# A change to a kernel

A Trainium2 kernel in Tile. Each change is traced through the code before it is run; then its result is given, and at the end why.

## The inputs

From the reference program:

~~~python
D_MODEL = 1024
BATCH = 1
SEQ = 2048
DEPTH = 1
GRID_W = 64
CTX_LEN = 256
D_MIX = D_MODEL
D_ATTN = D_MIX // 2
D_POOL = D_MIX - D_ATTN
MLA_HEADS = 4
QK_NOPE_DIM = 128
QK_ROPE_DIM = 64
QK_HEAD_DIM = QK_NOPE_DIM + QK_ROPE_DIM
V_HEAD_DIM = D_ATTN // MLA_HEADS
Q_LORA_RANK = 256
KV_LORA_RANK = 128
ROPE_AXIS_DIM = QK_ROPE_DIM // 2
ROPE_BASE = 10000.0
POOL_WINDOWS = (2, 4, 8, 16)
POOL_GROUPS = len(POOL_WINDOWS)
POOL_GROUP_DIM = D_POOL // POOL_GROUPS
Q_BLOCK = 128
NORM_EPS = 1e-6
OFF_CQ = 0
OFF_CKV = OFF_CQ + Q_LORA_RANK
OFF_KR = OFF_CKV + KV_LORA_RANK
OFF_GA = OFF_KR + QK_ROPE_DIM
OFF_PIN = OFF_GA + D_ATTN
OFF_GP = OFF_PIN + D_POOL
D_IN_PROJ = OFF_GP + D_POOL
kernel_name = "hymba_mla_pool_adaln_prefix"
_drawn_inputs = setup_inputs
def setup_inputs(seed: int = 0) -> dict:
    key = jax.random.key(seed)
    ks = jax.random.split(key, 20)
    f32 = jnp.float32
    nrm = lambda k, shape, s: jax.random.normal(k, shape, f32) * s
    return {
        "x": nrm(ks[0], (BATCH, SEQ, D_MODEL), 1.0),
        "c": nrm(ks[1], (BATCH, D_MODEL), 1.0),
        "ctx": nrm(ks[2], (BATCH, CTX_LEN, D_MODEL), 1.0),
        "c_ctx": nrm(ks[3], (D_MODEL,), 1.0),
        "w_mod": nrm(ks[4], (DEPTH, D_MODEL, 3 * D_MODEL), 0.5 * D_MODEL ** -0.5),
        "b_mod": nrm(ks[5], (DEPTH, 3 * D_MODEL), 0.02),
        "norm_g": 1.0 + nrm(ks[6], (DEPTH, D_MODEL), 0.1),
        "w_in": nrm(ks[7], (DEPTH, D_MODEL, D_IN_PROJ), D_MODEL ** -0.5),
        "q_lora_g": 1.0 + nrm(ks[8], (DEPTH, Q_LORA_RANK), 0.1),
        "w_uq": nrm(ks[9], (DEPTH, Q_LORA_RANK, MLA_HEADS * QK_HEAD_DIM), Q_LORA_RANK ** -0.5),
        "kv_lora_g": 1.0 + nrm(ks[10], (DEPTH, KV_LORA_RANK), 0.1),
        "w_ukv": nrm(ks[11], (DEPTH, KV_LORA_RANK, MLA_HEADS * (QK_NOPE_DIM + V_HEAD_DIM)), KV_LORA_RANK ** -0.5),
        "q_norm_g": 1.0 + nrm(ks[12], (DEPTH, QK_HEAD_DIM), 0.1),
        "k_norm_g": 1.0 + nrm(ks[13], (DEPTH, QK_HEAD_DIM), 0.1),
        "w_pool": nrm(ks[14], (DEPTH, POOL_GROUPS, POOL_GROUP_DIM, POOL_GROUP_DIM), POOL_GROUP_DIM ** -0.5),
        "pool_scale": 1.0 + nrm(ks[15], (DEPTH, D_POOL), 0.1),
        "w_out": nrm(ks[16], (DEPTH, D_MIX, D_MODEL), D_MIX ** -0.5),
    }
def setup_inputs(seed=0):
    import zlib
    import numpy as np
    out = dict(_drawn_inputs(seed))
    spreads = {}
    factors = {'ctx': 8.0,
     'c_ctx': 8.0,
     'b_mod': 5.518,
     'norm_g': 2.944,
     'q_lora_g': 8.0,
     'w_uq': 4.885,
     'kv_lora_g': 8.0,
     'q_norm_g': 8.0,
     'k_norm_g': 8.0,
     'pool_scale': 4.402}
    for name, (base, spread) in spreads.items():
        noise = np.random.default_rng([zlib.crc32(name.encode()), seed]).standard_normal(out[name].shape)
        drawn = base * np.exp(spread * noise) if base else spread * noise
        out[name] = __import__('jax').numpy.asarray(drawn.astype(out[name].dtype))
    for name, factor in factors.items():
        out[name] = (out[name] * factor).astype(out[name].dtype)
    return out
~~~

## The kernel

This version passes the check below.

~~~python
from contextlib import ExitStack
import concourse.bass as bass
import concourse.tile as tile
from concourse import mybir
from concourse.masks import make_identity
from concourse._compat import with_exitstack
F32 = mybir.dt.float32
F32R = mybir.dt.float32r
AF = mybir.ActivationFunctionType
ALU = mybir.AluOpType
AX = mybir.AxisListType
S, L, D = 2048, 256, 1024
KT = D // 128
H = 4
DN, DR, DV = 128, 64, 128
DQK = DN + DR
QR = 256
NTOK = 448
HB = 256
NKEY = L + S
NJ = NKEY // 128
EPS = 1e-6
SCALE = DQK ** -0.5
KW, VW = 768, 1152
CHUNKS = ((0, 512), (512, 512), (1024, 512), (1536, 512), (2048, 256))
G_A, G_PIN, G_P = 448, 960, 1472
@with_exitstack
def tile_hybrid_block(ctx: ExitStack, tc: tile.TileContext, x, c, cx, c_ctx, w_mod, b_mod, norm_g,
                      w_in, q_lora_g, w_uq, kv_lora_g, w_ukv, q_norm_g, k_norm_g, w_pool,
                      pool_scale, w_out, rope_t, edge_t, out):
    nc = tc.nc
    x, cx, out = x[0], cx[0], out[0]
    w_mod, w_in, w_uq, w_ukv, w_pool, w_out = (w[0] for w in (w_mod, w_in, w_uq, w_ukv, w_pool, w_out))
    b_mod, norm_g, q_lora_g, kv_lora_g = b_mod[0], norm_g[0], q_lora_g[0], kv_lora_g[0]
    q_norm_g, k_norm_g, pool_scale, c = q_norm_g[0], k_norm_g[0], pool_scale[0], c[0]
    cst = ctx.enter_context(tc.tile_pool(name="cst", bufs=1))
    sb = ctx.enter_context(tc.tile_pool(name="sb", bufs=1))
    sm = ctx.enter_context(tc.tile_pool(name="sm", bufs=3))
    ps = ctx.enter_context(tc.tile_pool(name="ps", bufs=1, space=bass.MemoryType.PSUM))
    dr = ctx.enter_context(tc.tile_pool(name="dr", bufs=1, space=bass.MemoryType.DRAM))
    BUFS = {"W": 5, "B": 8, "M": 6, "T": 10, "U": 5}
    PBUFS = {"A": 5, "X": 2, "O": 1}
    uid = [0]
    def nm(s):
        uid[0] += 1
        return f"{s}{uid[0]}"
    def st(tag, shape, dt=F32):
        return sb.tile([128] + list(shape), dt, tag=tag, bufs=BUFS[tag], name=nm(tag))
    def pt(tag, cols=512):
        return ps.tile([128, cols], F32, tag=tag, bufs=PBUFS[tag], name=nm("p" + tag))
    def small(n, tag):
        return sm.tile([128, n], F32, tag=tag, name=nm(tag))
    def split(src, hi, lo):
        nc.scalar.activation(out=hi, in_=src, func=AF.Copy)
        nc.vector.tensor_tensor(out=lo, in0=src, in1=hi.bitcast(F32), op=ALU.subtract)
    def rsqrt_mean(ssq, n, k, tag):
        t = small(k, tag + "m")
        nc.vector.tensor_scalar(out=t, in0=ssq, scalar1=1.0 / n, scalar2=EPS, op0=ALU.mult, op1=ALU.add)
        r = small(k, tag + "r")
        nc.gpsimd.tensor_tensor(out=r, in0=t, in1=nhalf[:, :k], op=ALU.pow)
        return r
    kd = dr.tile([H, 3, 128, 3, KW], F32, name="kd")
    vd = dr.tile([H, 2, 128, 2, VW], F32, name="vd")
    qd = dr.tile([H, 128, S], F32, name="qd")
    qrd = dr.tile([2, 128, S], F32, name="qrd")
    gad = dr.tile([H, 128, S], F32, name="gad")
    brd = dr.tile([2, H, 128, S], F32, name="brd")
    gated = dr.tile([D], F32, name="gated")
    rvd = dr.tile([16, 512], F32, name="rvd")
    ident = cst.tile([128, 128], F32, name="ident")
    make_identity(nc, ident)
    nhalf = cst.tile([128, 8], F32, name="nhalf")
    nc.vector.memset(nhalf, -0.5)
    junk = cst.tile([128, D], mybir.dt.bfloat16, name="junk")
    ones = cst.tile([128, 1], F32, name="ones")
    nc.vector.memset(ones, 1.0)
    def to_cols(vecs, name):
        rows = st("T", [128])
        n = 0
        for v in vecs:
            k = v.shape[0] // 128
            nc.sync.dma_start(out=rows[n:n + k, :], in_=v.rearrange("(a b) -> a b", b=128))
            n += k
        p = pt("X")
        nc.tensor.transpose(p[:, :n], rows[0:n, :], ident[0:n, 0:n])
        col = cst.tile([128, n], F32, name=name)
        nc.vector.tensor_copy(out=col, in_=p[:, :n])
        return col
    ccol = to_cols((c, c_ctx), "ccol")
    sc = cst.tile([128, 16], F32, name="sc")
    nc.scalar.activation(out=sc, in_=ccol, func=AF.Silu)
    half_src = {"c": (cx, 0)}
    for i in range(8):
        half_src[i] = (x, i * HB)
    xt = {}
    def load_x(hf):
        src, t0 = half_src[hf]
        t = st("B", [2, D])
        xt[hf] = t
        for k in range(2):
            nc.sync.dma_start(out=t[:, k], in_=src[t0 + k * 128:t0 + (k + 1) * 128, :])
            ssq = small(1, "xs")
            nc.scalar.activation(out=junk, in_=t[:, k], func=AF.Square, accum_out=ssq)
            r = rsqrt_mean(ssq, D, 1, "x")
            nc.vector.tensor_scalar(out=t[:, k], in0=t[:, k], scalar1=r, scalar2=None, op0=ALU.mult)
    scv = sc.rearrange("p (s k) -> p k s", k=KT)
    mcols = []
    for part in (1, 0):
        mp = [pt("A") for _ in range(2)]
        for k2 in range(KT // 2):
            wr = st("B", [2, D])
            nc.sync.dma_start(out=wr, in_=w_mod[k2 * 256:(k2 + 1) * 256, part * D:(part + 1) * D].rearrange("(k p) n -> p k n", p=128))
            for kk in range(2):
                k = 2 * k2 + kk
                for n in range(2):
                    nc.tensor.matmul(mp[n][0:2, :], lhsT=scv[:, k, :], rhs=wr[:, kk, n * 512:(n + 1) * 512],
                                     start=(k == 0), stop=(k == KT - 1))
        if part:
            load_x(0)
        mrow = st("M", [D])
        nc.scalar.copy(out=mrow[0:2, 0:512], in_=mp[0][0:2, :])
        nc.vector.tensor_copy(out=mrow[0:2, 512:1024], in_=mp[1][0:2, :])
        mc = pt("X")
        mcv = mc[:, 0:16].rearrange("p (k s) -> p k s", s=2)
        for k in range(KT):
            nc.tensor.transpose(mcv[:, k, :], mrow[0:2, k * 128:(k + 1) * 128], ident[0:2, 0:2])
        if part:
            col = to_cols((norm_g, b_mod, q_lora_g, kv_lora_g, q_norm_g[0:128], k_norm_g[0:128], pool_scale), "col")
            normc, bmc = col[:, 0:8], col[:, 8:32]
            qlc, kvlc, psc = col[:, 32:34], col[:, 34:35], col[:, 37:41]
        modc = cst.tile([128, KT, 2], F32, name=f"modc{part}")
        nc.vector.tensor_tensor(out=modc, in0=mcv, in1=bmc[:, part * 8:part * 8 + 8].unsqueeze(2).broadcast_to([128, KT, 2]),
                                op=ALU.add)
        mcols.append(modc)
    ac, shc = cst.tile([128, KT, 2], F32, name="ac"), mcols[1]
    nc.vector.scalar_tensor_tensor(out=ac, in0=mcols[0], scalar=1.0, in1=normc.unsqueeze(2).broadcast_to([128, KT, 2]),
                                   op0=ALU.add, op1=ALU.mult)
    FORDER = [(f, g) for g in range(H) for f in (G_PIN, G_P, G_A)]
    wq = []
    def load_w(n):
        f, g = FORDER[n % 12]
        raw = st("M", [KT, 128])
        nc.sync.dma_start(out=raw, in_=w_in[:, f + g * 128:f + (g + 1) * 128].rearrange("(k p) n -> p k n", p=128))
        w = st("B", [2, KT, 128], F32R)
        split(raw, w[:, 0], w[:, 1])
        wq.append(w)
    load_w(0)
    load_x(1)
    wth = [st("B", [2304], F32R) for _ in range(2)]
    wtl = st("W", [4608], F32R)
    wtok = [[w[:, 0:1792].rearrange("p (k n) -> p k n", k=4) for w in wth],
            [wtl[:, i * 1792:(i + 1) * 1792].rearrange("p (k n) -> p k n", k=4) for i in range(2)]]
    ukv = [[w[:, 1792:2304] for w in wth], [wtl[:, 3584 + i * 512:4096 + i * 512] for i in range(2)]]
    for kk in range(4):
        raw = st("M", [2, NTOK])
        nc.sync.dma_start(out=raw, in_=w_in[kk * 256:(kk + 1) * 256, 0:NTOK].rearrange("(k p) n -> p k n", p=128))
        k0 = kk % 2 * 2
        split(raw, wtok[0][kk // 2][:, k0:k0 + 2, :], wtok[1][kk // 2][:, k0:k0 + 2, :])
    uw_ = st("W", [4608], F32R)
    uq = [uw_[:, i * 1536:(i + 1) * 1536].rearrange("p (k n) -> p k n", k=2) for i in range(2)]
    wp_ = st("M", [2, H, 128], F32R)
    wph, wpl = wp_[:, 0], wp_[:, 1]
    raw = st("M", [H, 128])
    nc.sync.dma_start(out=raw, in_=w_pool.rearrange("g c d -> c g d"))
    split(raw, wph, wpl)
    raw = st("M", [H * 256])
    nc.sync.dma_start(out=raw, in_=w_ukv)
    nc.vector.tensor_scalar(out=raw, in0=raw, scalar1=kvlc, scalar2=None, op0=ALU.mult)
    for i in range(2):
        split(raw[:, i * 512:(i + 1) * 512], ukv[0][i], ukv[1][i])
    for k in range(2):
        raw = st("M", [H * DQK])
        nc.sync.dma_start(out=raw, in_=w_uq[k * 128:(k + 1) * 128, :])
        nc.vector.tensor_scalar(out=raw, in0=raw, scalar1=qlc[:, k:k + 1], scalar2=None, op0=ALU.mult)
        split(raw, uq[0][:, k, :], uq[1][:, k, :])
    gqk = cst.tile([128, 1], F32, name="gqk")
    nc.vector.tensor_tensor(out=gqk, in0=col[:, 35:36], in1=col[:, 36:37], op=ALU.mult)
    edge = cst.tile([128, 4, 16], F32, name="edge")
    nc.sync.dma_start(out=edge, in_=edge_t.partition_broadcast(128))
    gr = cst.tile([128, 2, 2, DR], F32, name="gr")
    for i, g in ((0, q_norm_g), (1, k_norm_g)):
        nc.sync.dma_start(out=gr[:, i, 0], in_=g[DN:].partition_broadcast(128))
        a, b = (gr[:, i, j].rearrange("p (a b c) -> p a b c", a=2, b=2) for j in range(2))
        for j in range(2):
            nc.vector.tensor_copy(out=b[:, :, j], in_=a[:, :, 1 - j])
    kg = gr[:, 1, 0]
    hT = {}
    def prod(hf):
        if hf not in xt:
            load_x(hf)
        t = xt.pop(hf)
        si = 1 if hf == "c" else 0
        hw = st("W", [2, KT, HB], F32R)
        hi, lo = hw[:, 0], hw[:, 1]
        hT[hf] = (hi, lo)
        for k2 in range(KT // 2):
            p = pt("X")
            pv = p.rearrange("p (k n) -> p k n", k=2)
            for kk in range(2):
                for k in range(2):
                    kt = k2 * 2 + kk
                    nc.tensor.transpose(pv[:, kk, k * 128:(k + 1) * 128], t[:, k, kt * 128:(kt + 1) * 128], ident)
            h = st("T", [2, HB])
            for kk in range(2):
                kt = k2 * 2 + kk
                nc.vector.tensor_scalar(out=h[:, kk, :], in0=pv[:, kk, :], scalar1=ac[:, kt, si:si + 1],
                                        scalar2=shc[:, kt, si:si + 1], op0=ALU.mult, op1=ALU.add)
            split(h, hi[:, k2 * 2:k2 * 2 + 2, :], lo[:, k2 * 2:k2 * 2 + 2, :])
            yield
    def tok(hf, k):
        hi, lo = hT[hf]
        is_c = hf == "c"
        c0 = QR if is_c else 0
        if not is_c:
            cs = st("U", [2, DR])
            nc.sync.dma_start(out=cs, in_=rope_t[hf * 2 + k])
            tab = st("U", [4, DR])
            nc.gpsimd.tensor_tensor(out=tab.rearrange("p (a b) d -> p a b d", a=2), in0=gr,
                                    in1=cs.unsqueeze(1).broadcast_to([128, 2, 2, DR]), op=ALU.mult)
        if True:
            j = k if is_c else 2 + hf * 2 + k
            t0 = 0 if is_c else hf * HB + k * 128
            ksl = slice(k * 128, (k + 1) * 128)
            p = pt("A")
            n = 0
            for kt in range(KT):
                wh, wl = (w[kt // 4][:, kt % 4, c0:NTOK] for w in wtok)
                for a, b in ((hi, wh), (hi, wl), (lo, wh)):
                    nc.tensor.matmul(p[:, c0:NTOK], lhsT=a[:, kt, ksl], rhs=b, start=(n == 0), stop=(n == 23))
                    n += 1
            u = st("T", [NTOK])
            nc.scalar.copy(out=u[:, c0:NTOK], in_=p[:, c0:NTOK])
            ssq = small(3, "us")
            for i, (a, b) in enumerate(((0, 256), (256, 384), (384, 448))):
                if i or not is_c:
                    nc.scalar.activation(out=junk[:, a:b], in_=u[:, a:b], func=AF.Square, accum_out=ssq[:, i:i + 1])
            rkv = rsqrt_mean(ssq[:, 1:2], 128, 1, "kv")
            nc.vector.tensor_scalar(out=u[:, 256:384], in0=u[:, 256:384], scalar1=rkv, scalar2=None, op0=ALU.mult)
            kr = sm.tile([128, DR], F32, tag="krp", bufs=2, name=nm("kr"))
            if is_c:
                nc.gpsimd.tensor_tensor(out=kr, in0=u[:, 384:448], in1=kg, op=ALU.mult)
            else:
                rq = rsqrt_mean(ssq[:, 0:1], QR, 1, "cq")
                nc.vector.tensor_scalar(out=u[:, 0:256], in0=u[:, 0:256], scalar1=rq, scalar2=None, op0=ALU.mult)
                kr2 = sm.tile([128, DR], F32, tag="krq", bufs=2, name=nm("kr2"))
                nc.gpsimd.tensor_tensor(out=kr, in0=u[:, 384:448], in1=tab[:, 2, :], op=ALU.mult)
                uv = u[:, 384:448].rearrange("p (a b c) -> p a b c", a=2, b=2)
                sv = tab[:, 3, :].rearrange("p (a b c) -> p a b c", a=2, b=2)
                kv2 = kr2.rearrange("p (a b c) -> p a b c", a=2, b=2)
                for b in range(2):
                    nc.gpsimd.tensor_tensor(out=kv2[:, :, b, :], in0=uv[:, :, 1 - b, :], in1=sv[:, :, b, :], op=ALU.mult)
                nc.gpsimd.tensor_tensor(out=kr, in0=kr, in1=kr2, op=ALU.add)
            yield
            first = 2 if is_c else 0
            tp = pt("X")
            for i in range(first, 3):
                nc.tensor.transpose(tp[:, i * 128:(i + 1) * 128], u[:, i * 128:(i + 1) * 128], ident)
            lh, ll = st("T", [3, 128], F32R), st("T", [3, 128], F32R)
            tv = tp[:, 0:384].rearrange("p (i n) -> p i n", i=3)
            split(tv[:, first:], lh[:, first:], ll[:, first:])
            yield
            kvp = [pt("A") for _ in range(2)]
            for b in range(2):
                for n, (a, w) in enumerate(((lh, 0), (lh, 1), (ll, 0))):
                    nc.tensor.matmul(kvp[b], lhsT=a[:, 2, :], rhs=ukv[w][b],
                                     start=(n == 0), stop=(n == 2))
            sk = small(H, "sk")
            vh, vl = st("T", [H, 128], F32R), st("T", [H, 128], F32R)
            kn = st("T", [H, 128])
            krs = st("U", [H, DR])
            for b in range(2):
                v4 = kvp[b].rearrange("p (h n) -> p h n", h=2)
                for i in range(2):
                    nc.scalar.activation(out=junk[:, 0:128], in_=v4[:, i, 0:128], func=AF.Square,
                                         accum_out=sk[:, 2 * b + i:2 * b + i + 1])
                split(v4[:, :, 128:256], vh[:, 2 * b:2 * b + 2, :], vl[:, 2 * b:2 * b + 2, :])
            nc.vector.tensor_scalar(out=sk, in0=sk, scalar1=ssq[:, 2:3], scalar2=None, op0=ALU.add)
            rk = rsqrt_mean(sk, DQK, H, "k")
            for b in range(2):
                v4 = kvp[b].rearrange("p (h n) -> p h n", h=2)
                nc.vector.tensor_tensor(out=kn[:, 2 * b:2 * b + 2, :], in0=v4[:, :, 0:128],
                                        in1=rk[:, 2 * b:2 * b + 2].unsqueeze(2).broadcast_to([128, 2, 128]),
                                        op=ALU.mult)
            nc.vector.tensor_tensor(out=krs, in0=kr.unsqueeze(1).broadcast_to([128, H, DR]),
                                    in1=rk.unsqueeze(2).broadcast_to([128, H, DR]), op=ALU.mult)
            kt_, ksl2 = j // 6, slice((j % 6) * 128, (j % 6 + 1) * 128)
            vt_, vsl = j // 9, slice((j % 9) * 128, (j % 9 + 1) * 128)
            nc.sync.dma_start(out=vd[:, vt_, :, 0, vsl].rearrange("h p n -> p h n"), in_=vh.bitcast(F32))
            nc.sync.dma_start(out=vd[:, vt_, :, 1, vsl].rearrange("h p n -> p h n"), in_=vl.bitcast(F32))
            if not is_c:
                qs = st("M", [H, DQK])
                qsf = qs.rearrange("p h n -> p (h n)")
                sqq = small(H, "sq")
                for b in range(2):
                    qp = pt("A")
                    n = 0
                    for i in range(2):
                        for a, w in ((lh, 0), (lh, 1), (ll, 0)):
                            nc.tensor.matmul(qp[:, 0:384], lhsT=a[:, i, :], rhs=uq[w][:, i, b * 384:(b + 1) * 384],
                                             start=(n == 0), stop=(n == 5))
                            n += 1
                    nc.scalar.copy(out=qsf[:, b * 384:(b + 1) * 384], in_=qp[:, 0:384])
                for h in range(H):
                    nc.scalar.activation(out=junk[:, 0:DQK], in_=qs[:, h, :], func=AF.Square, accum_out=sqq[:, h:h + 1])
                rq = rsqrt_mean(sqq, DQK, H, "q")
                nc.vector.tensor_tensor(out=qs, in0=qs, in1=rq.unsqueeze(2).broadcast_to([128, H, DQK]), op=ALU.mult)
                m1 = st("U", [H, DR])
                m2 = st("U", [H, DR])
                nc.gpsimd.tensor_tensor(out=m1, in0=qs[:, :, DN:], in1=tab[:, 0:1, :].broadcast_to([128, H, DR]),
                                        op=ALU.mult)
                for a in range(2):
                    for b in range(2):
                        o = a * 32 + b * 16
                        s = DN + a * 32 + (1 - b) * 16
                        nc.gpsimd.tensor_tensor(out=m2[:, :, o:o + 16], in0=qs[:, :, s:s + 16],
                                                in1=tab[:, 1:2, o:o + 16].broadcast_to([128, H, 16]), op=ALU.mult)
                nc.gpsimd.tensor_tensor(out=m1, in0=m1, in1=m2, op=ALU.add)
            yield
            tp = pt("X")
            for h in range(H):
                nc.tensor.transpose(tp[:, h * 128:(h + 1) * 128], kn[:, h, :], ident)
            kh, kl = st("T", [H, 128], F32R), st("T", [H, 128], F32R)
            khf, tpf = kh.rearrange("p h n -> p (h n)"), kl.rearrange("p h n -> p (h n)")
            nc.scalar.activation(out=khf, in_=tp, func=AF.Identity, scale=gqk)
            nc.vector.scalar_tensor_tensor(out=tpf, in0=tp, scalar=gqk, in1=khf.bitcast(F32),
                                           op0=ALU.mult, op1=ALU.subtract)
            nc.sync.dma_start(out=kd[:, kt_, :, 0, ksl2].rearrange("h p n -> p h n"), in_=kh.bitcast(F32))
            nc.sync.dma_start(out=kd[:, kt_, :, 1, ksl2].rearrange("h p n -> p h n"), in_=kl.bitcast(F32))
            tp = pt("X")
            for i in range(2):
                nc.tensor.transpose(tp[:, i * 128:(i + 1) * 128],
                                    krs[:, 2 * i:2 * i + 2, :].rearrange("p h n -> p (h n)"), ident)
            rh, rl = st("U", [2, 128], F32R), st("U", [2, 128], F32R)
            split(tp[:, 0:256].rearrange("p (i n) -> p i n", i=2), rh, rl)
            for b in range(2):
                for r, t in ((0, rh), (64, rl)):
                    nc.sync.dma_start(out=kd[b::2, kt_, r:r + 64, 2, ksl2].rearrange("h p n -> p h n"),
                                      in_=t[b * 64:(b + 1) * 64].bitcast(F32))
            if is_c:
                return
            tp = pt("X")
            for h in range(H):
                nc.tensor.transpose(tp[:, h * 128:(h + 1) * 128], qs[:, h, 0:DN], ident)
            qo = st("T", [H, 128])
            nc.scalar.copy(out=qo.rearrange("p h n -> p (h n)"), in_=tp)
            nc.sync.dma_start(out=qd[:, :, t0:t0 + 128].rearrange("h p n -> p h n"), in_=qo)
            tp = pt("X")
            for i in range(2):
                nc.tensor.transpose(tp[:, i * 128:(i + 1) * 128],
                                    m1[:, 2 * i:2 * i + 2, :].rearrange("p h n -> p (h n)"), ident)
            qro = st("U", [2, 128])
            nc.vector.tensor_copy(out=qro, in_=tp[:, 0:256].rearrange("p (i n) -> p i n", i=2))
            nc.sync.dma_start(out=qrd[:, :, t0:t0 + 128].rearrange("h p n -> p h n"), in_=qro)
    pinc = cst.tile([128, H, 16], F32, name="pinc")
    nc.vector.memset(pinc, 0.0)
    gpc = cst.tile([128, H, 8], F32, name="gpc")
    nc.vector.memset(gpc, 0.0)
    def feat_mm(n, halves, got):
        if n + 1 < 48:
            load_w(n + 1)
        w = wq.pop(0)
        p = pt("A")
        for i, hf in enumerate(halves):
            hi, lo = hT[hf]
            m = 0
            for kt in range(KT):
                for a, b in ((0, hi), (0, lo), (1, hi)):
                    nc.tensor.matmul(p[:, i * HB:(i + 1) * HB], lhsT=w[:, a, kt, :], rhs=b[:, kt, :],
                                     start=(m == 0), stop=(m == 23))
                    m += 1
            if i == 0:
                yield
        got.append(p)
    def feat(b):
        halves = (2 * b, 2 * b + 1)
        t0 = b * 512
        last = t0 + 512 == S
        o0 = max(t0 - 8, 0)
        o1 = S if last else t0 + 504
        a, e = o0 - t0 + 16, o1 - t0 + 16
        for g in range(H):
            got = []
            pin = st("T", [536])
            nc.gpsimd.tensor_copy(out=pin[:, 0:16], in_=pinc[:, g, :])
            yield from feat_mm(b * 12 + g * 3, halves, got)
            nc.scalar.copy(out=pin[:, 16:528], in_=got.pop())
            if last:
                nc.gpsimd.memset(pin[:, 528:536], 0.0)
            else:
                nc.gpsimd.tensor_copy(out=pinc[:, g, :], in_=pin[:, 512:528])
            rng = {g + 1: (a, e)}
            for m in range(g + 1, 1, -1):
                hh = 2 ** (m - 2)
                rng[m - 1] = (rng[m][0] - hh, rng[m][1] + hh)
            cur = pin
            for m in range(1, g + 2):
                lo_, hi_ = rng[m]
                nxt = st("T", [536])
                dl, dh = (1, 0) if m == 1 else (2 ** (m - 2), 2 ** (m - 2))
                nc.vector.tensor_tensor(out=nxt[:, lo_:hi_], in0=cur[:, lo_ - dl:hi_ - dl],
                                        in1=cur[:, lo_ + dh:hi_ + dh], op=ALU.add)
                cur = nxt
            if b == 0:
                nc.vector.tensor_tensor(out=cur[:, 16:24], in0=cur[:, 16:24], in1=edge[:, g, 0:8], op=ALU.mult)
            if last:
                nc.vector.tensor_tensor(out=cur[:, 520:528], in0=cur[:, 520:528], in1=edge[:, g, 8:16], op=ALU.mult)
            nc.vector.scalar_tensor_tensor(out=cur[:, a:e], in0=cur[:, a:e], scalar=1.0 / 2 ** (g + 1),
                                           in1=pin[:, a:e], op0=ALU.mult, op1=ALU.subtract)
            ph, pl = st("T", [536], F32R), st("T", [536], F32R)
            split(cur[:, a:e], ph[:, a:e], pl[:, a:e])
            yield
            gp = st("T", [520])
            nc.gpsimd.tensor_copy(out=gp[:, 0:8], in_=gpc[:, g, :])
            yield from feat_mm(b * 12 + g * 3 + 1, halves, got)
            nc.scalar.activation(out=gp[:, 8:520], in_=got.pop(), func=AF.Silu)
            if not last:
                nc.gpsimd.tensor_copy(out=gpc[:, g, :], in_=gp[:, 512:520])
            yield
            yield from feat_mm(b * 12 + g * 3 + 2, halves, got)
            ga = st("T", [512])
            nc.scalar.activation(out=ga, in_=got.pop(), func=AF.Silu)
            nc.sync.dma_start(out=gad[g, :, t0:t0 + 512], in_=ga)
            n0 = a
            while n0 < e:
                n1 = e if e - n0 <= 512 else n0 + 260
                pp = pt("O")
                for n, (w, r) in enumerate(((wph, ph), (wph, pl), (wpl, ph))):
                    nc.tensor.matmul(pp[:, 0:n1 - n0], lhsT=w[:, g, :], rhs=r[:, n0:n1],
                                     start=(n == 0), stop=(n == 2))
                bo = st("T", [512])
                nc.vector.scalar_tensor_tensor(out=bo[:, 0:n1 - n0], in0=pp[:, 0:n1 - n0], scalar=psc[:, g:g + 1],
                                               in1=gp[:, n0 - 8:n1 - 8], op0=ALU.mult, op1=ALU.mult)
                nc.sync.dma_start(out=brd[1, g, :, t0 + n0 - 16:t0 + n1 - 16], in_=bo[:, 0:n1 - n0])
                n0 = n1
            yield
    def gate_row():
        acc = st("M", [D])
        for k in range(KT):
            yield
            wr = st("M", [D])
            nc.sync.dma_start(out=wr, in_=w_mod[k * 128:(k + 1) * 128, 2 * D:3 * D])
            if k == 0:
                nc.vector.tensor_scalar(out=acc, in0=wr, scalar1=sc[:, 0:1], scalar2=None, op0=ALU.mult)
            else:
                nc.vector.scalar_tensor_tensor(out=acc, in0=wr, scalar=sc[:, k:k + 1], in1=acc,
                                               op0=ALU.mult, op1=ALU.add)
        yield
        g = st("M", [D])
        bm = st("M", [D])
        nc.sync.dma_start(out=bm[0:1, :], in_=b_mod[2 * D:3 * D].unsqueeze(0))
        for n in range(2):
            p = pt("X")
            nc.tensor.matmul(p[0:1, :], lhsT=ones, rhs=acc[:, n * 512:(n + 1) * 512], start=True, stop=True)
            nc.vector.tensor_tensor(out=g[0:1, n * 512:(n + 1) * 512], in0=p[0:1, :],
                                    in1=bm[0:1, n * 512:(n + 1) * 512], op=ALU.add)
        nc.sync.dma_start(out=gated.unsqueeze(0), in_=g[0:1, :])
    def run(*gens):
        for g in gens:
            for _ in g:
                pass
    def side(items):
        for it in items:
            if callable(it):
                it()
                yield
            else:
                yield from it()
    AT = (0, 1, 3, 5)
    KV_AT, ATT_AT, ATT_N = 76, 88, 3
    TOK_AT = dict(zip([(hf, k) for hf in (0, 1, "c", 2, 3, 4, 5, 6, 7) for k in range(2)],
                      (0, 4, 8, 12, 16, 20, 25, 30, 35, 40, 49, 54, 59, 64, 72, 75, 78, 81)))
    PROD_AT = {"c": (4, 2), 2: (20, 1), 4: (40, 2), 6: (64, 2)}
    GATE_AT = (30, 2)
    plan = {}
    for key, s0 in TOK_AT.items():
        g = tok(*key)
        for d in AT:
            plan.setdefault(s0 + d, []).insert(0, g)
    for hf, (s0, d) in PROD_AT.items():
        g = prod(hf)
        for i in range(4):
            plan.setdefault(s0 + d * i, []).append(g)
    g = gate_row()
    for i in range(10):
        plan.setdefault(GATE_AT[0] + GATE_AT[1] * i, []).append(g)
    K, V, qop = {}, {}, {}
    def load_k(h, tiles):
        for i in tiles:
            t = st("B", [3, KW], F32R)
            nc.sync.dma_start(out=t.bitcast(F32), in_=kd[h, i])
            K.setdefault(h, []).append(t)
    def load_v(h, tiles=(0, 1)):
        for i in tiles:
            t = st("B", [2, VW], F32R)
            nc.sync.dma_start(out=t.bitcast(F32), in_=vd[h, i])
            V.setdefault(h, []).append(t)
    qraw = {}
    def load_q(blk):
        h, qb = blk
        qn, qr = st("T", [512]), st("T", [512])
        rsl = slice(qb * 32, (qb + 1) * 32)
        nc.sync.dma_start(out=qn.rearrange("p (n r) -> p n r", n=16),
                          in_=qd[h].rearrange("p (n r) -> p n r", n=16)[:, :, rsl])
        r0 = (h % 2) * 64
        for i in range(2):
            nc.sync.dma_start(out=qr[i * 64:(i + 1) * 64, :].rearrange("p (n r) -> p n r", n=16),
                              in_=qrd[h // 2, r0:r0 + 64].rearrange("p (n r) -> p n r", n=16)[:, :, rsl])
        qraw[blk] = (qn, qr)
    def split_q(blk):
        h, qb = blk
        qn, qr = qraw.pop(blk)
        t = qslot[(h * 4 + qb) % 2]
        for a, raw in ((0, qn), (2, qr)):
            v = raw.rearrange("p (s n i r) -> p s i n r", s=2, n=4, i=2)
            tv = t.rearrange("p a (s i n r) -> p a s i n r", s=2, n=4, i=2)
            for s in range(2):
                split(v[:, s], tv[:, a, s], tv[:, a + 1, s])
        qop[blk] = t
    qslot, tbuf, pbuf = [], [], []
    blocks = [(h, qb) for h in range(H) for qb in range(4)]
    TP, RS = {}, {}
    def ksegs(c0, w):
        segs = []
        while w:
            i, o = divmod(c0, KW)
            n = min(w, KW - o)
            segs.append((i, o, n))
            c0, w = c0 + n, w - n
        return segs
    def scores(p, i):
        blk = blocks[p // 2]
        kt, q = K[blk[0]], qop[blk]
        q0 = (p % 2) * 256 + i * 128
        qs = slice(q0, q0 + 128)
        if i == 0:
            if p < 2:
                tbuf.append(st("W", [4, 2, NJ, 32]))
            TP[p] = tbuf[p % 2]
        mx = small(8, "mx")
        sp = []
        for n, (c0, w) in enumerate(CHUNKS):
            b = pt("A" if n < 4 else "X")
            s0 = 0
            for ki, o, sn in ksegs(c0, w):
                for m, (a, c) in enumerate(((0, 0), (0, 1), (1, 0), (2, 2), (3, 2))):
                    nc.tensor.matmul(b[:, s0:s0 + sn], lhsT=q[:, a, qs], rhs=kt[ki][:, c, o:o + sn],
                                     start=(m == 0), stop=(m == 4))
                s0 += sn
            nc.vector.reduce_max(mx[:, n:n + 1], b[:, :w], axis=AX.X)
            sp.append(b)
            if n < 4:
                yield
        ng = small(1, "nm")
        nc.vector.reduce_max(ng, mx[:, 0:5], axis=AX.X)
        nc.vector.tensor_scalar(out=ng, in0=ng, scalar1=-SCALE, scalar2=None, op0=ALU.mult)
        rs = small(5, f"rs{p % 2}{i}")
        for n, (c0, w) in enumerate(CHUNKS):
            e = st("T", [512])
            nc.scalar.activation(out=e[:, :w], in_=sp[n][:, :w], func=AF.Exp, bias=ng, scale=SCALE,
                                 accum_out=rs[:, n:n + 1])
            j0, j1 = c0 // 128, (c0 + w) // 128
            nc.vector.transpose(TP[p][:, :, i, j0:j1, :].rearrange("p q j b -> p j q b"),
                                e[:, :w].rearrange("p (j q b) -> p j q b", q=4, b=32))
        RS.setdefault(p // 2, []).append(rs)
        yield
    PT = {}
    def shuffle(p):
        src = TP.pop(p)
        if p < 2:
            pbuf.append(st("W", [4, 2, NJ, 32]))
        dst = pbuf[p % 2]
        for iq in range(4):
            for jq in range(4):
                nc.sync.dma_start(out=dst[32 * jq:32 * jq + 32, iq], in_=src[32 * iq:32 * iq + 32, jq])
        PT[p] = dst
    O = {}
    def pv(p):
        blk = blocks[p // 2]
        if p % 2 == 0:
            O[p // 2] = pt("O")
        o = O[p // 2][:, (p % 2) * 256:(p % 2) * 256 + 256]
        src = PT.pop(p).rearrange("p q i j b -> p (q i) j b")
        ts = []
        def halves(j2):
            t = st("M", [2, 2, 8, 32], F32R)
            s2 = src[:, :, 2 * j2:2 * j2 + 2, :].rearrange("p x j b -> p j x b")
            nc.scalar.activation(out=t[:, 0], in_=s2, func=AF.Copy)
            eng = nc.vector if j2 == 4 else nc.gpsimd
            eng.tensor_tensor(out=t[:, 1], in0=s2, in1=t[:, 0].bitcast(F32), op=ALU.subtract)
            ts.append(t)
        for j2 in range(NJ // 2):
            if j2 == 0:
                halves(0)
                halves(1)
            if j2 + 2 < NJ // 2:
                halves(j2 + 2)
            t = ts.pop(0)
            for jj in range(2):
                j = 2 * j2 + jj
                v = V[blk[0]][j // 9]
                vsl = slice((j % 9) * 128, (j % 9 + 1) * 128)
                for m, (a, c) in enumerate(((0, 0), (1, 0), (0, 1))):
                    nc.tensor.matmul(o, lhsT=v[:, a, vsl], rhs=t[:, c, jj], start=(j == 0 and m == 0),
                                     stop=(j == NJ - 1 and m == 2))
            yield
    def norm(n):
        h, qb = blocks[n]
        s4 = small(4, "s4")
        for i in range(4):
            nc.vector.reduce_sum(s4[:, i:i + 1], RS[n][i], axis=AX.X)
        nc.vector.reciprocal(out=s4, in_=s4)
        b = pt("X")
        nc.tensor.transpose(b[0:4, 0:128], s4, ident)
        rr = sm.tile([4, 128], F32, tag="rr", bufs=2, name=nm("rr"))
        nc.vector.tensor_copy(out=rr, in_=b[0:4, 0:128])
        nc.sync.dma_start(out=rvd[n].rearrange("(s n i r) -> s i n r", s=2, n=4, i=2)[0],
                          in_=rr[0:2].rearrange("i (n r) -> i n r", n=4))
        nc.sync.dma_start(out=rvd[n].rearrange("(s n i r) -> s i n r", s=2, n=4, i=2)[1],
                          in_=rr[2:4].rearrange("i (n r) -> i n r", n=4))
        rb = st("T", [512])
        nc.sync.dma_start(out=rb, in_=rvd[n].partition_broadcast(128))
        ga = st("T", [512])
        nc.sync.dma_start(out=ga, in_=gad[h, :, qb * 512:(qb + 1) * 512])
        nc.gpsimd.tensor_tensor(out=ga.rearrange("p (r n) -> p r n", n=16),
                                in0=ga.rearrange("p (r n) -> p r n", n=16),
                                in1=rb.rearrange("p (n r) -> p r n", n=16), op=ALU.mult)
        return ga
    def finish(n, gau):
        h, qb = blocks[n]
        br = st("T", [512])
        nc.vector.tensor_tensor(out=br.rearrange("p (r n) -> p r n", n=16),
                                in0=O.pop(n).rearrange("p (n r) -> p r n", n=16),
                                in1=gau.rearrange("p (r n) -> p r n", n=16), op=ALU.mult)
        nc.sync.dma_start(out=brd[0, h, :, qb * 512:(qb + 1) * 512], in_=br)
    wo = []
    def out_weights():
        for k2 in range(4):
            raw = st("B", [2, D])
            nc.sync.dma_start(out=raw, in_=w_out[k2 * 256:(k2 + 1) * 256, :].rearrange("(k p) n -> p k n", p=128))
            w = st("W", [2, 2, D], F32R)
            split(raw, w[:, 0], w[:, 1])
            wo.append(w)
    NP = 2 * len(blocks)
    def pv_all():
        for p in range(NP):
            if p % 2:
                gau = norm(p // 2)
            yield from pv(p)
            if p % 2:
                finish(p // 2, gau)
    LAG, PER = 22, 10
    pg = pv_all()
    def attn():
        done = 0
        for p in range(NP):
            if p % 2 == 0 and p // 2 + 1 < len(blocks):
                load_q(blocks[p // 2 + 1])
            gc = p * PER
            h = p // 8 + 1
            if h < H and p % 8 in (4, 5, 6):
                load_k(h, (p % 8 - 4,))
            for i in range(2):
                for _ in scores(p, i):
                    gc += 1
                    if gc % 20 == 15 and p // 2 + 1 < len(blocks):
                        split_q(blocks[p // 2 + 1])
                    while done < (gc - LAG) * 9 / PER:
                        next(pg)
                        done += 1
                    yield
            shuffle(p)
            if h < H and p % 8 == 7:
                load_v(h)
    run(prod(0), prod(1))
    load_x("c")
    load_x(2)
    at = attn()
    step = 0
    for b in range(4):
        if b:
            run(prod(2 * b + 1))
            if b < 3:
                load_x(2 * b + 2)
        for _ in feat(b):
            for g in plan.pop(step, ()):
                next(g, None)
            if step == KV_AT:
                load_k(0, (0, 1))
                load_v(0, (0,))
            if step == ATT_AT:
                load_k(0, (2,))
                load_q(blocks[0])
                load_v(0, (1,))
                qw = st("W", [2, 4, 512], F32R)
                qslot.extend(qw[:, i] for i in range(2))
                split_q(blocks[0])
            if step >= ATT_AT:
                for _ in range(ATT_N):
                    next(at)
            step += 1
    for _ in at:
        pass
    out_weights()
    for _ in pg:
        pass
    gb = st("M", [D])
    nc.sync.dma_start(out=gb, in_=gated.partition_broadcast(128))
    for t2 in range(8):
        t0 = t2 * HB
        br = st("B", [8, HB])
        nc.sync.dma_start(out=br, in_=brd[:, :, :, t0:t0 + HB].rearrange("a h p n -> p (a h) n"))
        bh, bl = st("B", [8, HB], F32R), st("B", [8, HB], F32R)
        split(br, bh, bl)
        for k in range(2):
            xr = st("M", [D])
            nc.sync.dma_start(out=xr, in_=x[t0 + k * 128:t0 + (k + 1) * 128, :])
            ksl = slice(k * 128, (k + 1) * 128)
            for n in range(2):
                nsl = slice(n * 512, (n + 1) * 512)
                b = pt("A")
                m = 0
                for kt in range(8):
                    w = wo[kt // 2]
                    for a, c in ((bh, 0), (bh, 1), (bl, 0)):
                        nc.tensor.matmul(b, lhsT=a[:, kt, ksl], rhs=w[:, c, kt % 2, nsl], start=(m == 0), stop=(m == 23))
                        m += 1
                o = st("T", [512])
                nc.vector.tensor_tensor(out=o, in0=b, in1=gb[:, nsl], op=ALU.mult)
                nc.gpsimd.tensor_tensor(out=xr[:, nsl], in0=o, in1=xr[:, nsl], op=ALU.add)
            nc.sync.dma_start(out=out[t0 + k * 128:t0 + (k + 1) * 128, :], in_=xr)
_INS = ['x', 'c', 'ctx', 'c_ctx', 'w_mod', 'b_mod', 'norm_g', 'w_in', 'q_lora_g', 'w_uq', 'kv_lora_g',
        'w_ukv', 'q_norm_g', 'k_norm_g', 'w_pool', 'pool_scale', 'w_out']
_TABS = ('rope_t', 'edge_t')
def _shape_tables():
    import numpy as np
    row = np.repeat(np.arange(S // 64, dtype=np.float32), 64)
    colp = np.tile(np.arange(64, dtype=np.float32), S // 64)
    inv = np.float32(10000.0) ** (-np.arange(16, dtype=np.float32) / np.float32(16))
    ar, ak = row[:, None] * inv, colp[:, None] * inv
    ang = np.concatenate([ar, ar, ak, ak], axis=-1).astype(np.float32)
    cos, sin = np.cos(ang).astype(np.float32), np.sin(ang).astype(np.float32)
    sin[:, 0:16] *= -1
    sin[:, 32:48] *= -1
    rope = np.stack([cos, sin], axis=1).reshape(16, 128, 2, DR)
    edge = np.ones((4, 16), np.float32)
    t = np.concatenate([np.arange(8), np.arange(S - 8, S)])
    for g in range(4):
        w = 2 ** (g + 1)
        cnt = np.clip(t - w // 2 + w, 0, S) - np.clip(t - w // 2, 0, S)
        edge[g] = (np.float32(w) / cnt.astype(np.float32)).astype(np.float32)
    return [np.ascontiguousarray(a) for a in (rope, edge.reshape(64))]
def kernel(**inputs):
    import numpy as _np
    import concourse.bacc as _bacc
    import concourse.tile as _tile
    from concourse import mybir as _mybir
    from concourse.bass_utils import run_bass_kernel_spmd as _run
    nc = _bacc.Bacc("TRN2", target_bir_lowering=False, num_devices=1, dynamic_dma_scratch_size=1024)
    arrays, args = {}, []
    vals = [(n, _np.ascontiguousarray(inputs[n])) for n in _INS]
    vals += list(zip(_TABS, _shape_tables()))
    for name, a in vals:
        arrays[f"in_{name}_dram"] = a
        args.append(nc.dram_tensor(f"in_{name}_dram", a.shape, _mybir.dt.from_np(a.dtype), kind="ExternalInput").ap())
    args.append(nc.dram_tensor("out_0_dram", (1, S, D), F32, kind="ExternalOutput").ap())
    with _tile.TileContext(nc, schedule_with_timeline_sim=True) as tc:
        tile_hybrid_block(tc, *args)
    r = _run(nc, [arrays], core_ids=[0])
    return r.results[0]["out_0_dram"]
~~~

## The check

Each version is built for the chip and then run in the instruction-level simulator with its race detector on. The run must end, and the outputs must be finite and agree with the reference within bounds. A version can fail by a data race, a semaphore race, a deadlock, NaN or inf, wrong values, a read of memory that it has not written, or a refusal by the build. The simulator fills memory that was never written with NaN and refuses most reads of bytes that still belong to an earlier tile. Tile gives a tile its slot at its first write; tiles of one tag take their slots in the order in which the code first writes them, while other ready work may be reordered; a deadlock over slots is found when the kernel is built.

## Change 1, to the kernel above

~~~diff
--- before.py
+++ after.py
@@ -466,10 +466,10 @@
             else:
                 yield from it()
     AT = (0, 1, 3, 5)
-    KV_AT, ATT_AT, ATT_N = 76, 88, 3
+    KV_AT, Q_AT, ATT_AT, ATT_N = 76, 83, 86, 3
     TOK_AT = dict(zip([(hf, k) for hf in (0, 1, "c", 2, 3, 4, 5, 6, 7) for k in range(2)],
-                      (0, 4, 8, 12, 16, 20, 25, 30, 35, 40, 49, 54, 59, 64, 72, 75, 78, 81)))
-    PROD_AT = {"c": (4, 2), 2: (20, 1), 4: (40, 2), 6: (64, 2)}
+                      (0, 4, 8, 12, 16, 20, 25, 30, 35, 40, 48, 52, 56, 60, 66, 70, 73, 76)))
+    PROD_AT = {"c": (4, 2), 2: (20, 1), 4: (40, 2), 6: (60, 2)}
     GATE_AT = (30, 2)
     plan = {}
     for key, s0 in TOK_AT.items():
@@ -687,7 +687,7 @@
             if step == KV_AT:
                 load_k(0, (0, 1))
                 load_v(0, (0,))
-            if step == ATT_AT:
+            if step == Q_AT:
                 load_k(0, (2,))
                 load_q(blocks[0])
                 load_v(0, (1,))
@@ -695,7 +695,7 @@
                 qslot.extend(qw[:, i] for i in range(2))
                 split_q(blocks[0])
             if step >= ATT_AT:
-                for _ in range(ATT_N):
+                for _ in range(min(ATT_N, 10 - (step - ATT_AT) * ATT_N)):
                     next(at)
             step += 1
     for _ in at:
~~~

### Trace

1. Diff by hunk. Hunk 1 splits the start of attention into `Q_AT` = 83 and `ATT_AT` = 86. It moves the `tok` starts of halves 4 to 7 and moves `prod(6)` to `(60, 2)`; this touches tags W, T, U, M, B, PSUM A and X, and the order of accesses to `hT`. Hunk 2 puts `load_k(0, (2,))`, `load_q`, `load_v(0, (1,))` and `split_q` at step 83. Hunk 3 limits how often `next(at)` runs inside `feat`.

2. Step numbering. In `feat`, each g yields three times inside `feat_mm` and three times outside, so 6 per g and 24 per b. The steps are 0..23, 24..47, 48..71 and 72..95. `run(prod(2 * b + 1))` falls before steps 24, 48 and 72.

3. The new zip by hand, 18 keys and 18 values: half 0 at 0,4; 1 at 8,12; "c" at 16,20; 2 at 25,30; 3 at 35,40; 4 at 48,52; 5 at 56,60; 6 at 66,70; 7 at 73,76. Each `tok` has segments at s0 + 0, 1, 3, 5.

4. Is every half complete when its first `tok` segment reads it? That segment, before the first yield, issues `nc.tensor.matmul(p[:, c0:NTOK], lhsT=a[:, kt, ksl], ...)` for all kt 0..7 of `hi` and `lo`. `prod` writes only `k2 * 2:k2 * 2 + 2` per `next`, so it needs four calls.
 - "c": calls at 4, 6, 8, 10; read at 16. Complete.
 - 2: calls at 20..23; read at 25. Complete.
 - 4: calls at 40, 42, 44, 46; read at 48. Complete.
 - 5: whole before 48; read at 56. 7: whole before 72; read at 73. Both complete.
 - 6: calls at 60, 62, 64, 66; read at 66. The same step, so the order inside it decides.

5. Order inside step 66. The token loop runs first, with `plan.setdefault(s0 + d, []).insert(0, g)`. The `prod` loop comes afterwards with `.append(g)`. `tok(5,1)` sits at 60, 61, 63, 65 and `tok(6,1)` starts at 70, so plan[66] is [tok(6,0), prod(6)]. `for g in plan.pop(step, ()): next(g, None)` calls `tok(6,0)` first. By then `prod(6)` has run k2 = 0, 1, 2, giving kt 0..5 of both halves.

6. Follow it. `hT[hf] = (hi, lo)` was set at step 60, so there is no Python KeyError. For kt = 6 and 7 the matmuls read `hi[:, 6]`, `lo[:, 6]`, `hi[:, 7]`, `lo[:, 7]`, columns 0..127. The writes of those, `split(h, hi[:, 6:8, :], lo[:, 6:8, :])`, are traced later in the same step. The dependency tracker follows traced accesses, so it makes the later write wait for this read and not the reverse. No line before it writes those bytes under this tile. `hw` has its slot since its first write at step 60, a reused W slot whose bytes came from an earlier tile. The read is refused as another tile's data.

7. Does the build stop earlier on W slots? At 60 the five hold `wtl`, `uw_`, hT4, hT5 and one free slot, since the last users of halves 2 and 3 (feat(1) and `tok(3,1)`) ended by step 47. hT6 fits. At 72 hT7 takes the remaining slot, or hT4's or hT5's after step 71. At 83 `qw` takes a slot: `tok(7,1)` last uses `uw_` and `ukv` at 79. `tbuf[0]` takes another.

8. DRAM loads. Step 76 loads K tiles 0 and 1, j 0..11, up to half 4, and V tile 0, j 0..8, up to half 3. All were stored by step 57. Step 83 loads K tile 2, V tile 1 and `qd`/`qrd`, which need `tok(7,1)`, whose last segment is at 81. Its stores are traced before 83, so these reads are ordered.

9. Counts in hunk 3: steps 86, 87, 88 give 3 each, 89 gives min(3, 1) = 1, and 90 on give `range` of a negative number, which is empty. Ten calls are exactly the ten yields of p = 0; `shuffle(0)` comes on the eleventh, after `feat`. The banks held are at most four A beside one for `feat_mm`, within five.

10. B tag at 83: K three, V two, and about two `load_w` tiles, with `wth` released after 79: seven of eight. T and U overlap keeps a spacing of 3 between `tok` calls, as at 72, 75, 78 before. No slot cycle appears in the printed lines.

11. Weighing. The one fault found is certain on every schedule: `tok(6,0)` reads kt 6..7 of half 6 ahead of the write that fills them. Tracing gives no ordering that could rescue it, so finite wrong values or a race are less likely labels than a refused stale read. The forecast is a read of bytes not yet written for this tile.

Verdict before the run: it reads memory that it has not written, or goes out of bounds (chance of passing: 3 in 100).

### Result

The version read memory that it had not written, or went out of bounds.

~~~text
RuntimeError: Attempt to read data for sbuf tensor W855_4620 (id: 677) accessed memory that's potentially conflicting with
  - W387_2079 (line 48, id: 317)
~~~

## Trying a fix

Steps 5 and 6 found it. Counting the code's names, `W855_4620` is half 6's `hw` and `W387_2079` is half 3's, whose slot bytes `kt` 6 and 7 still hold. The fourth `prod(6)` call must precede step 66; starting at 59 keeps its spacing and the token schedule.

~~~diff
--- before.py
+++ after.py
@@ -470,5 +470,5 @@
     TOK_AT = dict(zip([(hf, k) for hf in (0, 1, "c", 2, 3, 4, 5, 6, 7) for k in range(2)],
                       (0, 4, 8, 12, 16, 20, 25, 30, 35, 40, 48, 52, 56, 60, 66, 70, 73, 76)))
-    PROD_AT = {"c": (4, 2), 2: (20, 1), 4: (40, 2), 6: (60, 2)}
+    PROD_AT = {"c": (4, 2), 2: (20, 1), 4: (40, 2), 6: (59, 2)}
     GATE_AT = (30, 2)
     plan = {}
~~~

The calls fall at 59, 61, 63 and 65, so all eight `kt` of half 6 are written before `tok(6,0)` reads at 66. At 59 the W tag still has a slot, since halves 2 and 3 ended by 47. At 63 the T tag holds about nine of ten. The remaining risk is a slot or bank cycle in the later, denser token steps or in the early attention start; counts by hand leave room there. Chance of passing: 84 in 100.

The patched version passed the check.

The run confirms that the tie at step 66 was the fault and that no later slot or bank cycle stops this schedule; the patched version was not run on a chip. The patch cures the fault. It gives up only the start at 60: `prod(6)` begins one step earlier, and every other line of the change stays. The other `PROD_AT` entries already end before their first `tok` step, so none needs mending.

## Why change 1 failed

The deciding rule comes from the code and the checker: dependencies follow trace order, so a write traced later is made to wait for the read, and nothing makes the read wait for it.

The first passing kernel had `prod(6)` calls at 64, 66, 68 and 70, with `tok(6,0)` at 72. A chip would be harmed too: the matmuls would consume stale operands for two of eight kt, so the 128 tokens of `tok(6,0)` would get wrong latents, keys, values and queries (not run).

The trace in hindsight. The forecast was right, by the real cause. Steps 4 to 6 decided it.

Step 7 has a false statement: "At 72 hT7 takes the remaining slot". With `wtl`, `uw_`, hT4, hT5 and hT6, all five slots are taken, so hT7 can only reuse hT4's or hT5's, whose last readers are traced by step 71. The conclusion stands.

The patched version settles the doubts of steps 7 to 10 on slots, DRAM order and the ten calls, because it keeps the lines they rest on, with `prod(6)` one step earlier.

To carry over. When start steps of interleaved generators move, compute the last step of each producer against the first step of each consumer; where they tie, read the order inside the step from `insert(0, g)` and `append(g)`.
